# A change to a kernel

A Trainium2 kernel in raw Bass. Each change is traced through the code before it is run; then its result is given, and at the end why.

## The inputs

From the reference program:

~~~python
D_MODEL = 1024
BATCH = 1
SEQ = 256
DEPTH = 2
GDN_HEADS = D_MODEL // 256
GDN_DK = 128
GDN_DV = 128
GDN_CONV = 4
GDN_CHUNK = 64
MOBA_HEADS = D_MODEL // 128
MOBA_DH = 64
MOBA_BLOCK = 256
MOBA_TOPK = 3
MOBA_QCHUNK = 32
ROPE_DIMS = MOBA_DH // 4
ROPE_THETA = 500000.0
GDN_QK_W = GDN_HEADS * GDN_DK
GDN_V_W = GDN_HEADS * GDN_DV
MOBA_W = MOBA_HEADS * MOBA_DH
D_MIX = GDN_V_W + MOBA_W
IN_SPLITS = (GDN_QK_W, GDN_QK_W, GDN_V_W, GDN_HEADS, GDN_HEADS, GDN_V_W, MOBA_W, MOBA_W, MOBA_W)
N_IN = sum(IN_SPLITS)
D_FF = 256 * ((8 * D_MODEL // 3 + 255) // 256)
FFN_CONV = 3
DEEPNORM_ALPHA = (2 * DEPTH) ** 0.25
DEEPNORM_BETA = (8 * DEPTH) ** -0.25
LN_EPS = 1e-5
NORM_EPS = 1e-6
GRID_W = 64
CTX_LEN = 256
N_MIXERS = 2
RET_HEADS = 4
RET_QK_DIM = D_MODEL // RET_HEADS
RET_V_DIM = 2 * D_MODEL // RET_HEADS
RET_CHUNK = 128
NAT_HEAD_DIM = 32
NAT_HEADS = D_MODEL // NAT_HEAD_DIM
NAT_WIN_ROWS = 8
NAT_WIN_COLS = 16
MLP_HIDDEN = 4 * D_MODEL
ROPE_BASE = 10000.0
def setup_inputs(seed=0):
    out = dict(first_inputs(seed))
    for name, value in second_inputs(seed + 1).items():
        if name != "x":
            out[name + "_2"] = value
    return out
def setup_inputs(seed=0):
    import zlib
    import numpy as np
    out = dict(_drawn_inputs(seed))
    spreads = {}
    factors = {'gdn_norm_g': 8.0, 'ffn_conv_b': 8.0, 'ada_b_2': 3.209, 'nat_rpb_2': 64.0}
    for name, (base, spread) in spreads.items():
        noise = np.random.default_rng([zlib.crc32(name.encode()), seed]).standard_normal(out[name].shape)
        drawn = base * np.exp(spread * noise) if base else spread * noise
        out[name] = jnp.asarray(drawn.astype(out[name].dtype))
    for name, factor in factors.items():
        out[name] = (out[name] * factor).astype(out[name].dtype)
    return out
~~~

## The kernel

This version passes the check below. Parts that the changes do not touch are left out, as marked.

~~~python
from contextlib import ExitStack, contextmanager
import concourse.bass as bass
from concourse import mybir
F32 = mybir.dt.float32
F32R = mybir.dt.float32r
ALU = mybir.AluOpType
ACT = mybir.ActivationFunctionType
AX_X = mybir.AxisListType.X
P = 128
D = 1024
KT = D // P
SEQ = 256
NT = SEQ // P
# ... lines 14 to 26 left out
RAW_SLOTS, SPLIT_SLOTS, UNIT = 4, 2, 2048
NEG = -1e30
C_ID, C_TRI, C_BD, C_ONE, C_INC, C_STR, C_M1, C_LEV = (P * i for i in range(8))
# ... lines 30 to 36 left out
C_REV = C_FOLD + 24
C_END = C_REV + P
# ... lines 39 to 124 left out
        self.name, self.eng = name, eng
# ... lines 126 to 133 left out
    def gives(self, sem, by=1):
        self.made[sem] = self.made.get(sem, 0) + by
        return by
    def takes(self, sem, by=1):
        self.used[sem] = self.used.get(sem, 0) + by
        return self._value("used", self.used, sem)
# ... lines 140 to 148 left out
        before = {f"{kind} {sem}": v for kind, counts in kinds for sem, v in counts.items()}
# ... lines 150 to 160 left out
def build(nc, a, out):
    with ExitStack() as ctx:
        held = {}
        def on(name):
            if name not in held:
                held[name] = ctx.enter_context(nc.semaphore(name))
            return held[name]
# ... lines 168 to 170 left out
        cst = sb("cst", [C_END])
        raw = sb("raw", [RAW_SLOTS, UNIT])
        w_hi = sb("w_hi", [SPLIT_SLOTS, UNIT], F32R)
        w_lo = sb("w_lo", [SPLIT_SLOTS, UNIT], F32R)
        xs = sb("xs", [NT, D])
        rows = sb("rows", [3, P])
        par = sb("par", [3, P])
        rows2 = sb("rows2", [2, P])
        par2 = sb("par2", [2, P])
# ... lines 180 to 186 left out
        xt_hi = sb1("xt_hi", [KT, SEQ], F32R)
# ... lines 188 to 201 left out
        a_mat = sa("a_mat", [NT, 512])
# ... lines 203 to 286 left out
        ps = [ctx.enter_context(nc.psum_tensor(f"ps{i}", [P, 512], F32)) for i in range(8)]
        V, A, G, T = nc.vector, nc.scalar, nc.gpsimd, nc.tensor
        ident = cst[:, C_ID:C_ID + P]
        ones = cst[:, C_ONE:C_ONE + P]
        def heads(ap, n):
            return ap.rearrange("p (h c) -> p h c", h=n)
# ... lines 293 to 324 left out
        def split_hi(act):
            s, t = act.unit % RAW_SLOTS, act.unit % SPLIT_SLOTS
            act.unit += 1
            act.eng.wait_ge(on(f"raw_full{s}"), act.takes(f"raw_full{s}", 32))
            if act.started >= SPLIT_SLOTS:
# ... lines 330 to 334 left out
        def split_lo(dve):
            s, t = dve.unit % RAW_SLOTS, dve.unit % SPLIT_SLOTS
            dve.unit += 1
            for h in range(2):
                w = slice(h * UNIT // 2, (h + 1) * UNIT // 2)
                dve.eng.wait_ge(on("w_hi"), dve.takes("w_hi"))
                ins = nc.vector.tensor_tensor(w_lo[:, t, w], raw[:, s, w], w_hi[:, t, w].bitcast(F32), ALU.subtract)
            ins.then_inc(on("w_split"), dve.gives("w_split"))
        def unit_slot(pe):
            t = pe.unit % SPLIT_SLOTS
# ... lines 345 to 355 left out
        def release(pe, bank=7):
            t = (pe.unit - 1) % SPLIT_SLOTS
# ... lines 358 to 391 left out
        def pe_ada(pe, n):
            for _ in range(n):
# ... lines 394 to 402 left out
        def pe_fold(pe):
            for f in range(4):
                ins = T.matmul(ps[3][:, 24 * f:24 * f + 24], ada_row[:, hs(f)], cst[:, C_FOLD:C_FOLD + 24],
# ... lines 406 to 423 left out
            order, rule = rule[:1], rule[1:]
            while rule or att:
                order += rule[:1] + att[:1]
                rule, att = rule[1:], att[1:]
            return order
# ... lines 429 to 461 stand in the diff
                    _, ins = three(ps[7][:, 8 * t:8 * t + 8], xt_hi[:, k, t * P:(t + 1) * P],
                                   xt_lo[:, k, t * P:(t + 1) * P], ab_hi[:, k, :], ab_lo[:, k, :],
# ... lines 464 to 469 stand in the diff
                for j in range(2):
                    rows_product(pe, [[ps[PROJ_BANK[n] + t][:, :]] for t in range(NT)], xt_hi, xt_lo,
                                 range(4 * j, 4 * j + 4), j == 0, j == 1, "proj_ps" if j else None)
                if n == 2:
                    pe.eng.wait_ge(on("tok_out"), pe.takes("tok_out", 2))
# ... lines 475 to 484 left out
            for j in (1, 0):
                if j == 0:
                    pe.eng.wait_ge(on("mix_rule"), pe.takes("mix_rule", 2))
                for c in range(2):
                    if j == 0 and c == 1:
                        rows_by_tile(pe, [ps[6 + t][:, :] for t in range(NT)], xt_hi, xt_lo, range(4), False, True,
                                     sem="y_ps")
                        continue
                    rows_product(pe, [[ps[4 + 2 * c + t][:, :]] for t in range(NT)], xt_hi, xt_lo,
# ... lines 494 to 496 left out
        def pe_step(pe, step):
# ... lines 498 to 506 left out
            elif name == "gsum":
                pe.eng.wait_ge(on("gates"), pe.takes("gates"))
                for t in range(NT):
                    raw_g = gp[:, 16 + 4 * t:20 + 4 * t]
                    T.matmul(ps[7][:, 32 + 4 * t:36 + 4 * t], cst[:, C_TRI:C_TRI + P], raw_g, start=True, stop=True)
                    T.matmul(ps[7][:, 40 + 4 * t:44 + 4 * t], cst[:, C_BD:C_BD + P], raw_g, start=True, stop=True)
# ... lines 513 to 515 left out
                for t in range(NT):
                    for h in range(HG):
                        ins = T.matmul(ps[t][:, hs(h)], dec_y[:, t, hs(h)], cst[:, C_TRI:C_TRI + P],
                                       start=True, stop=True)
                    ins.then_inc(on("grow_ps"), pe.gives("grow_ps"))
            elif name == "kv":
                pe.eng.wait_ge(on("silu"), pe.takes("silu", 6))
                for t in range(NT):
                    for h in range(HG):
                        T.transpose(ps[2 + t][:, hs(h)], qkv[:, 4 + h, t * P:(t + 1) * P], ident)
                    for h in range(HG):
                        ins = T.transpose(ps[4 + 2 * t][:, hs(h)], qkv[:, 8 + h, t * P:(t + 1) * P], ident)
                    ins.then_inc(on("kv_ps"), pe.gives("kv_ps"))
            elif name == "kn":
                for t in range(NT):
                    pe.eng.wait_ge(on("kv_out"), pe.takes("kv_out"))
                    for h in range(HG):
                        ins = T.transpose(ps[2 + t][:, hs(h)], k_tok[:, t, hs(h)], ident)
                    ins.then_inc(on("rule_ps"), pe.gives("rule_ps"))
            elif name == "gram":
                for t in range(NT):
                    pe.eng.wait_ge(on("kn"), pe.takes("kn"))
                    tok = slice(t * P, (t + 1) * P)
                    for h in range(HG):
                        T.matmul(ps[t][:, hs(h)], kn[:, h, tok], kn[:, h, tok], start=True, stop=True)
                    for h in range(HG):
                        ins = T.matmul(ps[2 + t][:, hs(h)], qkv[:, h, tok], kn[:, h, tok], start=True, stop=True)
                    ins.then_inc(on("gram_ps"), pe.gives("gram_ps"))
            elif name == "turn":
                for t in range(NT):
                    pe.eng.wait_ge(on("gram"), pe.takes("gram"))
                    for h in range(HG):
                        T.transpose(ps[t][:, hs(h)], a_mat[:, t, hs(h)], ident)
                    for h in range(HG):
                        ins = T.transpose(ps[2 + t][:, hs(h)], attn[:, t, hs(h)], ident)
                    ins.then_inc(on("rule_ps"), pe.gives("rule_ps"))
            elif name == "y":
                for t in range(NT):
# ... lines 554 to 557 left out
                    for h in range(HG):
                        ins = T.matmul(ps[2 + t][:, hs(h)], m_lev[n % 2][:, t, hs(h)], x_inv[:, t, hs(h)],
                                       start=True, stop=True)
                    ins.then_inc(on("yy_ps"), pe.gives("yy_ps"))
            elif name == "x":
                for t in range(NT):
                    pe.eng.wait_ge(on("yy"), pe.takes("yy"))
                    if n < 5:
                        for h in range(HG):
                            T.matmul(ps[t][:, hs(h)], xt_inv[:, t, hs(h)], dec_y[:, t, hs(h)], start=True, stop=True)
                    for h in range(HG):
                        ins = T.matmul(ps[2 + t][:, hs(h)], dec_y[:, t, hs(h)], xt_inv[:, t, hs(h)],
                                       start=True, stop=True)
                    ins.then_inc(on("xx_ps"), pe.gives("xx_ps"))
            elif name == "uw":
                for t in range(NT):
# ... lines 574 to 576 left out
                    for h in range(HG):
                        T.matmul(ps[2 + t][:, hs(h)], xt_inv[:, t, hs(h)], v_beta[:, t, hs(h)], start=True, stop=True)
                    for h in range(HG):
                        ins = T.matmul(ps[t][:, hs(h)], k_bg[:, t, hs(h)], xt_inv[:, t, hs(h)], start=True, stop=True)
                    ins.then_inc(on("rule_ps"), pe.gives("rule_ps"))
                pe.eng.wait_ge(on("uw"), pe.takes("uw", 2))
            elif name == "ws":
# ... lines 584 to 586 left out
                for h in range(HG):
                    ins = T.matmul(ps[4][half, hs(h)], w_t[:, h, tok], state[:, hs(h)], start=True, stop=True)
                ins.then_inc(on("ws_ps"), pe.gives("ws_ps"))
                for h in range(HG):
                    ins = T.matmul(ps[t][half, hs(h)], qkv[:, h, tok], state[:, hs(h)], start=True, stop=True)
                ins.then_inc(on("os_ps"), pe.gives("os_ps"))
            elif name == "ov":
# ... lines 594 to 596 left out
                if n < N_CHUNKS - 1:
                    for h in range(HG):
                        ins = T.matmul(ps[4][:, hs(h)], k_dec[half, t, hs(h)], a_mat[half, t, hs(h)],
                                       start=True, stop=True)
                    ins.then_inc(on("st_ps"), pe.gives("st_ps"))
                for h in range(HG):
                    ins = T.matmul(ps[2 + t][half, hs(h)], att2[half, 1, t, h * P + lo:h * P + lo + CHUNK],
                                   a_mat[half, t, hs(h)], start=True, stop=True)
                ins.then_inc(on("ov_ps"), pe.gives("ov_ps"))
            elif name == "out":
                pe.eng.wait_ge(on("o_rule"), pe.takes("o_rule"))
                for h in range(HG):
                    ins = T.transpose(ps[n][:, hs(h)], attn[:, n, hs(h)], ident)
                ins.then_inc(on("rule_ps"), pe.gives("rule_ps"))
            elif name == "mt":
# ... lines 612 to 616 left out
                for j in range(4):
                    f = 4 * g + j
                    ins = T.transpose(ps[6][:, hs(j)], qk_tok[:, t, 2 * f:2 * f + 2, :].rearrange("p h d -> p (h d)"),
                                      ident)
# ... lines 621 to 631 left out
            elif name == "mb":
                for b in range(2):
                    pe.eng.wait_ge(on("prob"), pe.takes("prob"))
                    for j in range(3):
                        ins = T.transpose(ps[6 + b][:, hs(j)], pm[:, b, hs(j)], ident)
# ... lines 637 to 646 left out
        def pe_norm(pe, src, bank=4, fold=False):
            if fold:
                pe_fold(pe)
            for t in range(NT):
# ... lines 651 to 653 left out
                for k in range(KT):
                    ins = T.transpose(ps[bank + 2 * t + k // 4][:, hs(k % 4)], src(t)[:, k * P:(k + 1) * P], ident)
                ins.then_inc(on("xnt_ps"), pe.gives("xnt_ps"))
            pe.eng.wait_ge(on("xT"), pe.takes("xT", NT))
        def pe_ffn(pe, l):
            def up(j):
                up_unit(pe, [ps[4 + j % 4][:, 0:SEQ], ps[4 + j % 4][:, SEQ:2 * SEQ]], xt_hi, xt_lo, "up_ps")
# ... lines 661 to 695 left out
        def sp_layer(sp, l):
# ... lines 697 to 710 left out
                fetch(sp, cols_unit(w_up, j * P, D_FF + j * P))
            with sp.turns("up", (FT - 2) // 4) as i:
                for j in range(2, 6):
                    c = i * (4 * P) + j * P
                    fetch(sp, cols_unit(w_up, c, c + D_FF))
# ... lines 716 to 722 stand in the diff
            pool.eng.wait_ge(on("p_step"), pool.given("p_step"))
            def as_rows(v):
                return v.rearrange("(r c) -> r c", c=P)
            r = 0
            for v in ("ln_g_2", "ln_b_2"):
                pool.eng.dma_start(rows2[r:r + 32, 0, :], a[v].rearrange("l n (r c) -> (l n r) c", c=P)).then_inc(
                    on("rows2_in"), pool.gives("rows2_in", 16))
                r += 32
            pool.eng.dma_start(rows2[64:72, 0, :], a["c_2"].rearrange("a (r c) -> (a r) c", c=P)).then_inc(
                on("rows2_in"), pool.gives("rows2_in", 16))
            pool.eng.dma_start(rows2[72:80, 0, :], as_rows(a["c_ctx_2"])).then_inc(
                on("rows2_in"), pool.gives("rows2_in", 16))
            pool.eng.dma_start(rows2[0:96, 1, :], a["ada_b_2"].rearrange("l (r c) -> (l r) c", c=P)).then_inc(
                on("rows2_in"), pool.gives("rows2_in", 16))
# ... lines 737 to 762 left out
        def pool_mixer(pool, l):
# ... lines 764 to 766 left out
            for step in [*EARLY, *mixer_steps()]:
                name, n = step if isinstance(step, tuple) else (step, 0)
                if name == "ss":
                    pool.eng.wait_ge(on("pow_in"), pool.takes("pow_in"))
                    G.tensor_tensor(gp[:, 64:80], gp[:, 64:80],
                                             cst[:, C_MISC:C_MISC + 1].to_broadcast([P, 16]), ALU.pow).then_inc(
                                                 on("pow_out"), pool.gives("pow_out"))
                elif name == "kv":
                    pool.eng.wait_ge(on("gate_x"), pool.takes("gate_x"))
                    for t in range(NT):
                        pool.eng.wait_ge(on("kv_out"), pool.takes("kv_out"))
                        for dst, at in ((k_bg, 112), (k_dec, 120)):
                            ins = G.tensor_tensor(heads(dst[:, t, :], HG), heads(k_tok[:, t, :], HG),
# ... lines 780 to 790 left out
                elif name == "ob":
                    pool.eng.wait_ge(on("pow_in"), pool.takes("pow_in"))
                    at = 176 + 4 * n
                    G.tensor_tensor(gp[:, at:at + 4], gp[:, at:at + 4],
                                             cst[:, C_MISC:C_MISC + 1].to_broadcast([P, 4]), ALU.pow).then_inc(
                                                 on("pow_out"), pool.gives("pow_out"))
        def pool_level(pool, n, t):
            lev = cst[:, C_LEV + n * P:C_LEV + (n + 1) * P]
            G.tensor_tensor(heads(m_lev[n % 2][:, t, :], HG), heads(att2[:, 0, t, :], HG),
                                     over_heads(lev, HG), ALU.mult).then_inc(on("m_lev"), pool.gives("m_lev"))
        def pool_norm(pool):
            for t in range(NT):
                pool.eng.wait_ge(on("pow_in"), pool.takes("pow_in"))
                c = 32 * t + 16
                G.tensor_tensor(small[:, c:c + 1], small[:, c:c + 1],
                                         cst[:, C_MISC:C_MISC + 1], ALU.pow).then_inc(
                                             on("pow_out"), pool.gives("pow_out"))
        def act_copy(dst, src):
            return A.activation(dst, src, ACT.Copy)
# ... lines 810 to 831 stand in the diff
            act.eng.wait_ge(on("par"), act.given("par"))
            for u in range(6):
                act.eng.wait_ge(on("qkv_ps"), act.takes("qkv_ps"))
                b = ps[4 + u % 3] if u % 3 < 2 else ps[0]
                for g in range(2):
# ... lines 837 to 847 left out
            for n in range(4):
                split_hi(act)
                act.eng.wait_ge(on("proj_ps"), act.takes("proj_ps"))
                for t in range(NT):
# ... lines 852 to 854 left out
                    elif n == 3:
                        ins = act_copy(v_tok[:, t, :], src)
                    else:
                        ins = act_copy(qk_tok[:, t, HM * (n - 1):HM * n, :], heads(src, HM))
# ... lines 859 to 862 left out
            for step in mixer_steps():
                if step == ("out", 0):
                    act.eng.wait_ge(on("ada_used"), ADA_UNITS * (l + 1))
                    act_copy(ada_row, ps[5][:, :]).then_inc(on("ada_row"), act.gives("ada_row"))
# ... lines 867 to 869 left out
            for _ in range(3):
                split_hi(act)
        def act_step(act, step):
# ... lines 873 to 895 left out
            elif name == "kn":
                for t in range(NT):
                    act.eng.wait_ge(on("rule_ps"), act.takes("rule_ps"))
                    act_copy(kn[:, :, t * P:(t + 1) * P], heads(ps[2 + t][:, :], HG)).then_inc(
                        on("kn"), act.gives("kn"))
            elif name == "turn":
                for t in range(NT):
                    act.eng.wait_ge(on("rule_ps"), act.takes("rule_ps"))
                    act_copy(att2[:, 0, t, :], ps[t][:, :]).then_inc(on("turn_A"), act.gives("turn_A"))
                    act_copy(att2[:, 1, t, :], ps[2 + t][:, :]).then_inc(on("turn_q"), act.gives("turn_q"))
            elif name == "y":
                for t in range(NT):
                    act.eng.wait_ge(on("yy_ps"), act.takes("yy_ps"))
                    act_copy(dec_y[:, t, :], ps[2 + t][:, :]).then_inc(on("yy"), act.gives("yy"))
            elif name == "uw":
                for t in range(NT):
                    act.eng.wait_ge(on("rule_ps"), act.takes("rule_ps"))
                    act_copy(d_inc[:, t, :], ps[2 + t][:, :]).then_inc(on("a_step"), act.gives("a_step"))
                    act_copy(w_t[:, :, t * P:(t + 1) * P], heads(ps[t][:, :], HG)).then_inc(
                        on("uw"), act.gives("uw"))
            elif name == "out":
                act.eng.wait_ge(on("rule_ps"), act.takes("rule_ps"))
                act_copy(xt_hi[:, 0:HG, n * P:(n + 1) * P], heads(ps[n][:, :], HG)).then_inc(
                    on("o_hi"), act.gives("o_hi"))
            elif name == "mt":
                act.eng.wait_ge(on("att_ps"), act.takes("att_ps"))
                act_copy(qk_t[:, 4 * (n % 2):4 * (n % 2) + 4, (n // 2) * P:(n // 2 + 1) * P],
                                 heads(ps[6][:, :], 4)).then_inc(on("qk_t"), act.gives("qk_t"))
# ... lines 924 to 932 left out
            elif name == "mb":
                for b in range(2):
                    act.eng.wait_ge(on("att_ps"), act.takes("att_ps"))
                    act_copy(pm_t[:, b, :], ps[6 + b][:, 0:3 * P]).then_inc(on("prob_t"), act.gives("prob_t"))
            elif name == "mc":
                for b in range(2):
                    r = slice(DH * b, DH * b + DH)
                    act.eng.wait_ge(on("att_ps"), act.takes("att_ps"))
                    act_copy(xt_hi[r, 4 + n, :], ps[6 + b][r, 0:2 * P]).then_inc(on("a_hi"), act.gives("a_hi"))
        def act_norm(act, hi, bank=4, mods=None):
            for t in range(NT):
                act.eng.wait_ge(on("xnt_ps"), act.takes("xnt_ps"))
                for g in range(2):
                    src = heads(ps[bank + 2 * t + g][:, :], 4)
                    if mods:
                        gain, bias, fine = mods
                        for k in range(4 * g, 4 * g + 4):
                            A.activation(fine[:, t, k, :], ps[4 + 2 * t + g][:, hs(k % 4)], ACT.Identity,
# ... lines 951 to 954 left out
                    act_copy(hi[:, 4 * g:4 * g + 4, t * P:(t + 1) * P], src).then_inc(
                        on("x_hi"), act.gives("x_hi"))
        def act_context(act, t):
            act.eng.wait_ge(on("xnt_ps"), act.takes("xnt_ps"))
            for k in range(KT):
                A.activation(xf1[:, t, k, :], ps[4 + 2 * t + k // 4][:, hs(k % 4)], ACT.Identity,
# ... lines 961 to 963 left out
            act_copy(zt_hi[:, :, t * P:(t + 1) * P], xf1[:, t, :, :]).then_inc(on("c_hi"), act.gives("c_hi"))
        def act_ffn(act, l):
# ... lines 966 to 979 left out
            def up_end(j, f):
                act.eng.wait_ge(on("gated"), act.takes("gated"))
                act_copy(h_hi[:, bass.ds(f, 1), :], hid[:, j % 4, 1:2, :]).then_inc(on("h_hi"), act.gives("h_hi"))
# ... lines 983 to 988 left out
            for n in range(FT // 2):
                split_hi(act)
                if l + 1 == DEPTH:
                    if n == 3:
                        act.eng.wait_ge(on("coef"), act.takes("coef"))
                        act_gates(act, (0, 1))
                    if n in (5, 7):
# ... lines 996 to 1010 stand in the diff
                    on("v_step"), dve.gives("v_step"))
                dve.eng.wait_ge(on("v_step"), dve.given("v_step"))
        def dve_mixer(dve, l):
            dve.eng.wait_ge(on("ab_hi"), dve.takes("ab_hi"))
            V.tensor_tensor(ab_lo[:, :, :], lay[:, 136:200].rearrange("p (k n) -> p k n", n=8),
# ... lines 1016 to 1018 left out
            for u in range(6):
# ... lines 1020 to 1028 left out
                split_lo(dve)
            for n in range(3):
                split_lo(dve)
                split_lo(dve)
# ... lines 1033 to 1036 left out
            for step in mixer_steps():
                dve_step(dve, step)
                if step == ("mt", 0):
                    split_lo(dve)
                    split_lo(dve)
                elif step == ("oc", 1):
                    split_lo(dve)
            for _ in range(2):
                split_lo(dve)
        def dve_step(dve, step):
# ... lines 1047 to 1054 left out
            elif name == "gate":
# ... lines 1056 to 1075 left out
                for half in range(2):
                    tsc(gm[:, :, half, :], two_by(gp[:, 16:24]), cst[:, C_HALF + half:C_HALF + half + 1], None,
                                ALU.mult).then_inc(on("v_step"), dve.gives("v_step"))
                for t in range(NT):
                    ins = tt(heads(dec_y[:, t, :], HG), over_heads(ones, HG),
                             per_head(gp[:, 16 + 4 * t:20 + 4 * t], P), ALU.mult)
                    ins.then_inc(on("v_step" if t == 0 else "gates"), dve.gives("v_step" if t == 0 else "gates"))
                for t in range(NT):
                    tt(heads(silu_z[:, t, :], HG), heads(silu_z[:, t, :], HG), over_heads(lay[:, 8:136], HG),
                               ALU.mult).then_inc(on("v_step"), dve.gives("v_step"))
            elif name == "gsum":
# ... lines 1087 to 1098 left out
                for t in range(NT):
                    dve.eng.wait_ge(on("grow_ps"), dve.takes("grow_ps"))
                    tt(heads(dec_y[:, t, :], HG), heads(ps[t][:, :], HG),
# ... lines 1102 to 1106 left out
                for t in range(NT):
                    dve.eng.wait_ge(on("gate_act"), dve.takes("gate_act"))
                    d = heads(dec_y[:, t, :], HG)
                    tt(heads(d_inc[:, t, :], HG), d, over_heads(cst[:, C_INC:C_INC + P], HG), ALU.mult).then_inc(
                        on("v_step"), dve.gives("v_step"))
                    tt(heads(d_beta[:, t, :], HG), d, over_heads(cst[:, C_STR:C_STR + P], HG), ALU.mult).then_inc(
                        on("v_step"), dve.gives("v_step"))
                    dve.eng.wait_ge(on("v_step"), dve.given("v_step"))
                    tt(heads(d_beta[:, t, :], HG), heads(d_beta[:, t, :], HG),
                               per_head(gp[:, 24 + 4 * t:28 + 4 * t], P), ALU.mult).then_inc(
                                   on("v_step"), dve.gives("v_step"))
            elif name == "kv":
                for t in range(NT):
                    dve.eng.wait_ge(on("kv_ps"), dve.takes("kv_ps"))
                    tt(heads(k_tok[:, t, :], HG), heads(ps[2 + t][:, :], HG),
                               per_head(gp[:, 68 + 8 * t:72 + 8 * t], P), ALU.mult).then_inc(
                                   on("v_step"), dve.gives("v_step"))
                    tt(heads(v_beta[:, t, :], HG), heads(ps[4 + 2 * t][:, :], HG),
                               per_head(gp[:, 24 + 4 * t:28 + 4 * t], P), ALU.mult).then_inc(
                                   on("kv_out"), dve.gives("kv_out"))
            elif name == "gram":
                dve.eng.wait_ge(on("v_step"), dve.given("v_step"))
                for t in range(NT):
                    dve.eng.wait_ge(on("gram_ps"), dve.takes("gram_ps"))
                    tt(a_mat[:, t, :], ps[t][:, :], d_beta[:, t, :], ALU.mult).then_inc(
# ... lines 1132 to 1134 left out
            elif name == "turn":
                dve.eng.wait_ge(on("v_step"), dve.given("v_step"))
                for t in range(NT):
                    id4 = over_heads(ident, HG)
                    xi, xti = heads(x_inv[:, t, :], HG), heads(xt_inv[:, t, :], HG)
                    tt(xi, heads(a_mat[:, t, :], HG), over_heads(cst[:, C_M1:C_M1 + P], HG), ALU.mult).then_inc(
# ... lines 1141 to 1144 left out
                    tt(heads(m_lev[1][:, t, :], HG), heads(att2[:, 0, t, :], HG),
                       over_heads(cst[:, C_LEV + P:C_LEV + 2 * P], HG), ALU.mult).then_inc(
                           on("m_lev"), dve.gives("m_lev"))
                    tt(xti, heads(att2[:, 0, t, :], HG), over_heads(cst[:, C_LEV:C_LEV + P], HG), ALU.mult).then_inc(
# ... lines 1149 to 1161 left out
            elif name == "ws":
# ... lines 1163 to 1167 left out
                tt(a_mat[half, t, :], d_inc[half, t, :], ps[4][half, :], ALU.subtract).then_inc(
                    on("v_new"), dve.gives("v_new"))
            elif name == "ov":
                t, c = n // 2, 144 + 4 * n
                dve.eng.wait_ge(on("os_ps"), dve.takes("os_ps"))
                if n < N_CHUNKS - 1:
# ... lines 1174 to 1177 left out
                    tt(heads(state[:, :], HG), heads(state[:, :], HG), per_head(gp[:, c:c + 4], P), ALU.mult).then_inc(
# ... lines 1179 to 1182 left out
            elif name == "oa":
                t = n
                dve.eng.wait_ge(on("ov_ps"), dve.takes("ov_ps", 2))
                o = heads(attn[:, t, :], HG)
                tt(o, heads(ps[t][:, :], HG), per_head(gp[:, 104 + 4 * t:108 + 4 * t], P), ALU.mult).then_inc(
# ... lines 1188 to 1191 left out
            elif name == "ob":
                t = n
                o = heads(attn[:, t, :], HG)
# ... lines 1195 to 1202 left out
                V.tensor_reduce(r, heads(x_inv[:, t, :], HG), AX_X, ALU.add).then_inc(
# ... lines 1204 to 1206 left out
            elif name == "oc":
                t = n
                o, r = heads(attn[:, t, :], HG), gp[:, 176 + 4 * t:180 + 4 * t]
# ... lines 1210 to 1214 left out
            elif name == "out":
# ... lines 1216 to 1218 left out
                tt(xt_lo[dst], heads(ps[t][:, :], HG), xt_hi[dst].bitcast(F32), ALU.subtract).then_inc(
                    on("mix_rule"), dve.gives("mix_rule"))
            elif name == "mt" and n % 2 == 0:
                t = n // 2
                x1, x2 = qk_tok[:, t, :, 0:8], qk_tok[:, t, :, 8:16]
                cos = over_heads(cst[:, C_COS + 8 * t:C_COS + 8 * t + 8], 2 * HM)
                sin = over_heads(cst[:, C_SIN + 8 * t:C_SIN + 8 * t + 8], 2 * HM)
# ... lines 1226 to 1230 left out
            elif name == "ma":
                for b in range(2):
                    m = 8 * b
                    dve.eng.wait_ge(on("ma_ps"), dve.takes("ma_ps"))
                    tt(pm[:, b, :], ps[6 + b][:, 0:3 * P], cst[:, C_CAUSAL:C_CAUSAL + 3 * P], ALU.add).then_inc(
# ... lines 1236 to 1254 left out
            elif name == "mc":
                for b in range(2):
# ... lines 1257 to 1259 left out
                    tt(xt_lo[r, 4 + n, :], ps[6 + b][r, 0:2 * P], xt_hi[r, 4 + n, :].bitcast(F32),
# ... lines 1261 to 1271 left out
        def dve_norm(dve, halves, n, hi, lo, fine=None, behind_sums=None):
            bank = 4 - 4 * n
            def residual(c, t):
                x = xs[:, t, 512 * c:512 * c + 512]
# ... lines 1276 to 1281 left out
            for t in range(NT):
# ... lines 1283 to 1286 left out
                dve_statistics(dve, xs[:, t, :], t)
# ... lines 1288 to 1291 left out
            for t in range(NT):
                dve.eng.wait_ge(on("pow_out"), dve.takes("pow_out"))
                c = 32 * t
                V.scalar_tensor_tensor(xn1[:, t, :], xs[:, t, :], small[:, c + 12:c + 13], ln_gb[:, n, 0, :],
                                       ALU.subtract, ALU.mult).then_inc(on("v_step"), dve.gives("v_step"))
                dve.eng.wait_ge(on("v_step"), dve.given("v_step"))
                V.scalar_tensor_tensor(xs[:, t, :], xn1[:, t, :], small[:, c + 16:c + 17], ln_gb[:, n, 1, :],
                                       ALU.mult, ALU.add).then_inc(on("xn"), dve.gives("xn"))
            if fine is not None:
                split_lo(dve)
            for t in range(NT):
                for g in range(2):
                    dve.eng.wait_ge(on("x_hi"), dve.takes("x_hi"))
                    x = (slice(None), slice(4 * g, 4 * g + 4), slice(t * P, (t + 1) * P))
                    src = fine[:, t, 4 * g:4 * g + 4, :] if fine is not None else heads(ps[4 - bank + 2 * t + g][:, :], 4)
                    ins = V.tensor_tensor(lo[x], src, hi[x].bitcast(F32), ALU.subtract)
                ins.then_inc(on("xT"), dve.gives("xT"))
            if fine is None:
                split_lo(dve)
        def dve_ffn(dve):
            def up(j, f):
# ... lines 1313 to 1325 left out
                split_lo(dve)
# ... lines 1327 to 1345 left out
            for _ in range(FT // 2 - 1):
                split_lo(dve)
# ... lines 1348 to 1361 left out
        def dve_mods(dve):
            dve.eng.wait_ge(on("mod_raw"), dve.takes("mod_raw", DEPTH))
            for l in range(DEPTH):
                V.tensor_tensor(mod[:, l, :, :], mod[:, l, :, :], per_head(par2[:, 1, 48 * l:48 * l + 48], 2),
                                         ALU.add).then_inc(on("v_step"), dve.gives("v_step"))
                dve.eng.wait_ge(on("v_step"), dve.given("v_step"))
            def ln(i, j):
                c = 8 * (2 * i + j)
                return par2[:, 0, c:c + 8], par2[:, 0, 32 + c:40 + c]
# ... lines 1371 to 1377 left out
        def x_of(t):
            return xc[:, t, :] if t < NT else xs[:, t - NT, :]
        def stream_of(t):
            return 1 if t < NT else 0
        def pe_turned(pe, src, banks, ends_unit=False):
            for k in range(KT):
                ins = T.transpose(ps[banks[k // 4]][:, hs(k % 4)], src[:, k * P:(k + 1) * P], ident)
# ... lines 1385 to 1388 left out
        def act_turned(act, t, banks, n):
# ... lines 1390 to 1394 left out
            for g in range(2):
# ... lines 1396 to 1400 left out
                act_copy(zt_hi[:, 4 * g:4 * g + 4, t * P:(t + 1) * P], fine[:, 4 * g:4 * g + 4, :]).then_inc(
# ... lines 1402 to 1417 left out
        def act_gates(act, streams):
            for s in streams:
                act.eng.wait_ge(on("gate_ps"), act.takes("gate_ps"))
                for j in range(2):
                    act_copy(gate_b[:, s, 512 * j:512 * j + 512], ps[4 + 2 * s + j][:, :]).then_inc(
# ... lines 1423 to 1527 left out
        def pool_powers(pool, tiles):
            for t in tiles:
                pool.eng.wait_ge(on("pow_in"), pool.takes("pow_in"))
                c = 32 * (t % 2) + 16
                G.tensor_tensor(small[:, c:c + 1], small[:, c:c + 1], cst[:, C_MISC:C_MISC + 1], ALU.pow).then_inc(
# ... lines 1533 to 1672 left out
        def act_head(act):
# ... lines 1674 to 1680 left out
            for n in range(2):
                act.eng.wait_ge(on("proj_ps"), act.takes("proj_ps"))
                for f in range(2):
                    act_copy(rqk[:, n, f, 0:SEQ], ps[2 * n + f][:, 0:SEQ]).then_inc(
# ... lines 1685 to 1687 left out
            for t in ALL:
                act_copy(rv[:, t, :], ps[4 + t][:, :]).then_inc(on("rv"), act.gives("rv"))
# ... lines 1690 to 1694 left out
            for t in ALL:
                act.eng.wait_ge(on("rt_ps"), act.takes("rt_ps"))
                act_copy(rt_hi[:, :, t * P:(t + 1) * P], heads(ps[4 + t][:, :], 4)).then_inc(
# ... lines 1698 to 1716 left out
        def dve_head(dve, h, last_head):
# ... lines 1718 to 1801 left out
            for t in ALL:
                dve.eng.wait_ge(on("rt_hi"), dve.takes("rt_hi"))
                x = slice(t * P, (t + 1) * P)
                V.tensor_tensor(rt_lo[:, :, x], heads(ps[4 + t][:, :], 4), rt_hi[:, :, x].bitcast(F32),
                                ALU.subtract).then_inc(on("rt"), dve.gives("rt"))
        def pool_ret(pool):
            with pool.turns("ret", RH):
                pool.eng.wait_ge(on("pow_in"), pool.takes("pow_in"))
                G.tensor_tensor(r_stat[:, :, 8], r_stat[:, :, 8],
                                         cst[:, C_MISC:C_MISC + 1].to_broadcast([P, 4]), ALU.pow).then_inc(
# ... lines 1812 to 1886 left out
        def act_mlp(act, tiles):
            streams = sorted({stream_of(t) for t in tiles})
            n_tok = len(tiles) * P
            def step(what, b, c):
                for j in range(2):
                    if what == "up":
# ... lines 1893 to 1897 left out
                        for f in range(2):
                            act.eng.wait_ge(on("hm"), act.takes("hm"))
                            act_copy(hh_hi[:, b, 2 * j + f, 0:n_tok], hm[:, 2 * j + f, 0:n_tok]).then_inc(
# ... lines 1901 to 1907 left out
        def dve_mlp(dve, tiles):
            n_tok = len(tiles) * P
            streams = sorted({stream_of(t) for t in tiles})
            def step(what, b, c):
                if c is last_down:
                    return
                for j in range(2):
                    if what == "up":
# ... lines 1916 to 1921 left out
                        split_lo(dve)
# ... lines 1923 to 1927 left out
                    else:
                        dve.eng.wait_ge(on("y_add"), dve.given("y_add"))
                        dve_add(dve, j, tiles, down_banks(j, tiles))
                        split_lo(dve)
# ... lines 1932 to 1969 left out
        def pool_nat(pool):
# ... lines 1971 to 1974 left out
            for f in range(NF):
# ... lines 1976 to 1985 left out
                for h in range(4):
                    ins = G.tensor_tensor(nb_win[:, b, h, :, :], nb_win[:, b, h, :, :],
                                          over_heads(cst[:, C_NAT:C_NAT + GRID_W], 6), ALU.add)
# ... lines 1989 to 2003 left out
        def pe_nat(pe):
# ... lines 2005 to 2031 left out
            def turned(g):
                pe.eng.wait_ge(on("n_diag"), g + 1)
                for h in range(4):
# ... lines 2035 to 2037 left out
                    for k in range(4):
                        ins = T.matmul(ps[T_BANK[i % 3]][:, hs(k)], npr[:, g % 3, h, hs(k)], nd[:, g % 2, h, :],
# ... lines 2040 to 2071 left out
        def act_nat(act):
            for c in range(2):
# ... lines 2074 to 2078 left out
                for t in ALL:
                    act_copy(nv[:, t, 512 * c:512 * c + 512], ps[4 * c + t][:, :]).then_inc(
# ... lines 2081 to 2095 left out
            def take(g, h):
                act.eng.wait_ge(on("nt_ps"), 4 * g + h + 1)
                act_copy(npt[g % 2][:, h, :, :], heads(ps[T_BANK[(4 * g + h) % 3]][:, :], 4)).then_inc(
                    on("n_pt_act"), act.gives("n_pt_act"))
            for g in range(GROUPS + 4):
                if g >= 4 and g % 2:
                    f = (g - 4) // 2
                    act.eng.wait_ge(on("no_ps"), act.takes("no_ps"))
                    act_copy(nt_hi[:, f, :], ps[7][:, 0:SEQ]).then_inc(on("nt_hi"), act.gives("nt_hi"))
# ... lines 2105 to 2114 left out
            for _ in range(4):
# ... lines 2116 to 2118 left out
        def dve_nat(dve):
            split_lo(dve)
            split_lo(dve)
            split_lo(dve)
            dve.eng.wait_ge(on("zs_new"), dve.takes("zs_new", len(ALL)))
            for f in range(NF):
                split_lo(dve)
# ... lines 2126 to 2140 left out
            def take(g, h):
                dve.eng.wait_ge(on("nt_ps"), 4 * g + h + 1)
                V.tensor_copy(npt[g % 2][:, h, :, :], heads(ps[T_BANK[(4 * g + h) % 3]][:, :], 4)).then_inc(
                    on("n_pt_dve"), dve.gives("n_pt_dve"))
            def diagonals(g):
# ... lines 2146 to 2148 left out
                V.tensor_tensor(nd[:, g % 2, :, :], over_heads(cst[:, C_REV:C_REV + P], 4),
                                per_head(nsm[:, g % 3, 8:12], P), ALU.mult).then_inc(
                                    on("n_diag"), dve.gives("n_diag"))
            for g in range(GROUPS + 4):
# ... lines 2153 to 2167 left out
                if g == GROUPS:
                    split_lo(dve)
            for _ in range(2):
                split_lo(dve)
            dve.eng.wait_ge(on("gate_b"), dve.takes("gate_b", 2))
            open_hh(dve)
            for c in range(2):
# ... lines 2175 to 2177 left out
                if c == 0:
                    split_lo(dve)
            for t in LAT:
                dve_normal(dve, t)
            for t in LAT:
                dve_turned(dve, t)
            split_lo(dve)
        block = ctx.enter_context(nc.Block())
# ... lines 2186 to 2193 stand in the diff
            sp_mlp(sp, 0)
            sp_nat(sp)
            sp_mlp(sp, 1)
            for t in range(NT):
                sp.eng.wait_ge(on("x_out"), sp.takes("x_out"))
                eng.dma_start(out.rearrange("b (t p) d -> p (b t) d", p=P)[:, t, :], xs[:, t, :]).then_inc(
                    on("stored"), sp.gives("stored", 16))
            sp.eng.wait_ge(on("stored"), sp.given("stored"))
        @block.gpsimd
        def _(eng):
# ... lines 2204 to 2209 stand in the diff
                if l + 1 < DEPTH:
                    pool_params(pool, l + 1)
                pool_norm(pool)
                if l + 1 == DEPTH:
                    eng.dma_start(xc0[:, :, :], a["ctx_2"].rearrange("b (t p) d -> p (b t) d", p=P)).then_inc(
# ... lines 2215 to 2236 left out
        def _(eng):
            act = Lane("scalar", eng)
            act_start(act)
            for l in range(DEPTH):
                act_mixer(act, l)
                act.eng.wait_ge(on("fold_ps"), act.takes("fold_ps"))
                act_copy(mod[:, l, :, :].rearrange("p (g f) s -> p g f s", f=4),
                         ps[3][:, 0:96].rearrange("p (f g s) -> p g f s", f=4, s=2)).then_inc(
                             on("mod_raw"), act.gives("mod_raw"))
                act_norm(act, xt_hi, 0)
                act_ffn(act, l)
                if l + 1 < DEPTH:
                    act_norm(act, xt_hi)
# ... lines 2250 to 2254 left out
            act_mlp(act, ALL)
            act_norm4(act, (4, 5))
            act_nat(act)
            act_mlp(act, LAT)
        @block.vector
# ... lines 2260 to 2266 stand in the diff
                if l + 1 == DEPTH:
                    dve_mods(dve)
                dve_ffn(dve)
                if l + 1 < DEPTH:
                    dve_norm(dve, 1, 1, xt_hi, xt_lo)
# ... lines 2272 to 2284 left out
            dve_mlp(dve, LAT)
            dve_final(dve)
        @block.tensor
        def _(eng):
            pe = Lane("tensor", eng)
# ... lines 2290 to 2296 stand in the diff
                pe_ffn(pe, l)
                if l + 1 < DEPTH:
                    pe_norm(pe, lambda t: xs[:, t, :])
            pe_ret(pe)
            pe_mlp(pe, 0, ALL)
# ... lines 2302 to 2314 left out
def kernel(**inputs):
# ... lines 2316 to 2319 left out
    arrays["table_1"], arrays["table_2"] = constants()
# ... lines 2321 to 2323 left out
~~~

## The check

Each version is built for the chip and then run in the instruction-level simulator with its race detector on. The run must end, and the outputs must be finite and agree with the reference within bounds. A version can fail by a data race, a semaphore race, a deadlock, NaN or inf, wrong values, a read of memory that it has not written, or a refusal by the build. The simulator fills memory that was never written with NaN and refuses most reads of bytes that still belong to an earlier tile. The race detector takes semaphore waits and drains, with what follows from them, as order. Queue order serves between TensorE's matmuls and transposes, except in the row-tile case below; on another engine it does not order a compute instruction's write after an earlier compute instruction's read, whatever the distance. It also counts as data races, when nothing orders them, two engines on one PSUM bank and 32-partition quadrant, reads included; two matmuls from different row tiles of one tiling mode into one bank and quadrant; and two Pool instructions in which different Q7 cores both read or both write the same 16 partitions, the cores being counted from each operand's start partition. A wait on an engine's compute instruction covers its earlier compute instructions. Most reads of SBUF or PSUM bytes last written under another tensor's name are refused, padding included.

## Change 1, to the kernel above

~~~diff
--- before.py
+++ after.py
@@ -429,33 +429,42 @@
         def hs(h):
             return slice(h * P, (h + 1) * P)
         def pe_start(pe):
-            pe.eng.wait_ge(on("cst_in"), pe.takes("cst_in", 16))
-            pe.eng.wait_ge(on("rows2_in"), pe.takes("rows2_in", 80))
-            for n in range(2):
-                ins = T.transpose(ps[6][:, hs(n)], rows2[:, n, :], ident)
-            ins.then_inc(on("par2_ps"), pe.gives("par2_ps"))
-            pe.eng.wait_ge(on("x_in"), pe.takes("x_in", 16))
+            pe.eng.wait_ge(on("warm"), pe.takes("warm"))
+            pe_warm(5)
+            pe.eng.wait_ge(on("ident_in"), pe.takes("ident_in", 16))
             for t in range(NT):
+                pe.eng.wait_ge(on(f"x_in{t}"), pe.takes(f"x_in{t}", 16))
                 for k in range(KT):
                     ins = T.transpose(ps[2 * t + k // 4][:, hs(k % 4)], xs[:, t, k * P:(k + 1) * P], ident)
-            ins.then_inc(on("x0_ps"), pe.gives("x0_ps"))
+                ins.then_inc(on("x0_ps"), pe.gives("x0_ps"))
+            pe_warm(4)
+        def pe_warm(n):
+            for _ in range(n):
+                T.matmul(ps[6][:, :], a_mat[:, 0, 0:P], a_mat[:, 0, :], start=True, stop=True)
         def pe_params(pe):
             pe.eng.wait_ge(on("rows_in"), pe.takes("rows_in", 16 * 8))
             for n in range(3):
                 ins = T.transpose(ps[6][:, hs(n)], rows[:, n, :], ident)
             ins.then_inc(on("par_ps"), pe.gives("par_ps"))
+        def pe_params2(pe):
+            pe.eng.wait_ge(on("rows2_in"), pe.takes("rows2_in", 80))
+            for n in range(2):
+                ins = T.transpose(ps[7][:, hs(n)], rows2[:, n, :], ident)
+            ins.then_inc(on("par2_ps"), pe.gives("par2_ps"))
         def pe_mixer(pe, l):
             for u in range(6):
                 if u >= 3:
                     pe.eng.wait_ge(on("conv"), pe.takes("conv"))
+                if u == 3 and l == 0:
+                    pe.eng.wait_ge(on("cs_in"), pe.takes("cs_in"))
                 b = ps[4 + u % 3] if u % 3 < 2 else ps[0]
                 if u == 0 and l == 0:
                     pe.eng.wait_ge(on("x0"), pe.takes("x0", 4))
                 up_unit(pe, [b[:, 0:SEQ], b[:, SEQ:2 * SEQ]], xt_hi, xt_lo, "qkv_ps")
                 if u == 0:
+                    pe_params(pe)
                     if l == 0:
-                        pe.eng.wait_ge(on("par2"), pe.takes("par2"))
-                    pe_params(pe)
+                        pe_params2(pe)
             pe.eng.wait_ge(on("ab_split"), pe.takes("ab_split"))
             for t in range(NT):
                 for k in range(KT):
@@ -464,6 +473,8 @@
                                    k == 0, k == KT - 1)
             ins.then_inc(on("ab_ps"), pe.gives("ab_ps"))
             pe.eng.wait_ge(on("conv"), pe.takes("conv", 3))
+            if l == 0:
+                pe.eng.wait_ge(on("cst_in"), pe.takes("cst_in", 16))
             for n in range(4):
                 if n == 3:
                     pe.eng.wait_ge(on("tok_out"), pe.takes("tok_out", 2))
@@ -716,7 +727,6 @@
             for j in range(FT // 2):
                 fetch(sp, rows_unit(w_down, 2 * j, 0, n_k=2, width=D))
         def pool_start(pool):
-            pool.eng.dma_start(cst[:, :], a["table_1"]).then_inc(on("cst_in"), pool.gives("cst_in", 16))
             G.memset(rows[:, :, :], 0.0).then_inc(on("p_step"), pool.gives("p_step"))
             G.memset(rows2[:, :, :], 0.0).then_inc(on("p_step"), pool.gives("p_step"))
             G.memset(cs[:, :, :], 0.0).then_inc(on("cs_zero"), pool.gives("cs_zero"))
@@ -810,22 +820,25 @@
         def act_start(act):
             act.started = 0
             act.used["w_used"] = 1
+            for t in range(NT):
+                act.eng.wait_ge(on("x0_ps"), act.takes("x0_ps"))
+                for g in range(2):
+                    act_copy(xt_hi[:, 4 * g:4 * g + 4, t * P:(t + 1) * P], heads(ps[2 * t + g][:, :], 4)).then_inc(
+                        on("start_hi"), act.gives("start_hi"))
             for _ in range(SPLIT_SLOTS):
                 split_hi(act)
+        def act_params2(act):
             act.eng.wait_ge(on("par2_ps"), act.takes("par2_ps"))
-            act_copy(par2[:, :, :], ps[6][:, 0:2 * P]).then_inc(on("par2"), act.gives("par2"))
+            act_copy(par2[:, :, :], ps[7][:, 0:2 * P]).then_inc(on("par2"), act.gives("par2"))
             act.eng.wait_ge(on("par2"), act.given("par2"))
             act.eng.wait_ge(on("cs_zero"), act.takes("cs_zero"))
             A.activation(cs[:, :, 22:24], par2[:, 0, 64:80].rearrange("p (n k) -> p k n", n=2), ACT.Silu).then_inc(
                 on("cs_in"), act.gives("cs_in"))
-            act.eng.wait_ge(on("x0_ps"), act.takes("x0_ps"))
-            for t in range(NT):
-                for g in range(2):
-                    act_copy(xt_hi[:, 4 * g:4 * g + 4, t * P:(t + 1) * P], heads(ps[2 * t + g][:, :], 4)).then_inc(
-                        on("start_hi"), act.gives("start_hi"))
         def act_mixer(act, l):
             act.eng.wait_ge(on("par_ps"), act.takes("par_ps"))
             act_copy(par[:, :, :], ps[6][:, 0:3 * P]).then_inc(on("par"), act.gives("par"))
+            if l == 0:
+                act_params2(act)
             act.eng.wait_ge(on("lay_in"), act.takes("lay_in", 64))
             act_copy(ab_hi[:, :, :], lay[:, 136:200].rearrange("p (k n) -> p k n", n=8)).then_inc(
                 on("ab_hi"), act.gives("ab_hi"))
@@ -996,15 +1009,16 @@
                         act_context(act, (n - 5) // 2)
         def dve_start(dve):
             dve.eng.sem_inc(on("w_split"), RAW_SLOTS)
-            for _ in range(SPLIT_SLOTS):
-                split_lo(dve)
-            dve.eng.wait_ge(on("x0_ps"), dve.takes("x0_ps"))
+            V.memset(a_mat[:, 0, :], 0.0).then_inc(on("warm"), dve.gives("warm"))
             for t in range(NT):
+                dve.eng.wait_ge(on("x0_ps"), dve.takes("x0_ps"))
                 for g in range(2):
                     dve.eng.wait_ge(on("start_hi"), dve.takes("start_hi"))
                     x = (slice(None), slice(4 * g, 4 * g + 4), slice(t * P, (t + 1) * P))
                     V.tensor_tensor(xt_lo[x], heads(ps[2 * t + g][:, :], 4), xt_hi[x].bitcast(F32),
                                             ALU.subtract).then_inc(on("x0"), dve.gives("x0"))
+            for _ in range(SPLIT_SLOTS):
+                split_lo(dve)
         def taps(dve, dst, src, weights):
             for d, w in enumerate(weights, 1):
                 V.scalar_tensor_tensor(dst[:, d:SEQ], src[:, 0:SEQ - d], w, dst[:, d:SEQ], ALU.mult, ALU.add).then_inc(
@@ -2186,8 +2200,11 @@
         @block.sync
         def _(eng):
             sp = Lane("sync", eng)
-            eng.dma_start(xs[:, :, :], a["x"].rearrange("b (t p) d -> p (b t) d", p=P)).then_inc(
-                on("x_in"), sp.gives("x_in", 16))
+            eng.dma_start(cst[:, C_ID:C_ID + P], a["table_1"][:, C_ID:C_ID + P]).then_inc(
+                on("ident_in"), sp.gives("ident_in", 16))
+            for t in range(NT):
+                eng.dma_start(xs[:, t, :], a["x"].rearrange("b (t p) d -> p (b t) d", p=P)[:, t, :]).then_inc(
+                    on(f"x_in{t}"), sp.gives(f"x_in{t}", 16))
             for l in range(DEPTH):
                 sp_layer(sp, l)
             sp_ret(sp)
@@ -2204,6 +2221,7 @@
             pool = Lane("gpsimd", eng)
             pool_start(pool)
             pool_params(pool, 0)
+            eng.dma_start(cst[:, P:C_END], a["table_1"][:, P:C_END]).then_inc(on("cst_in"), pool.gives("cst_in", 16))
             for l in range(DEPTH):
                 pool_mixer(pool, l)
                 pool_gains(pool, l)
@@ -2260,7 +2278,8 @@
         def _(eng):
             dve = Lane("vector", eng)
             dve_start(dve)
-            dve.eng.wait_ge(on("x_in"), dve.takes("x_in", 16))
+            for t in range(NT):
+                dve.eng.wait_ge(on(f"x_in{t}"), dve.takes(f"x_in{t}", 16))
             for l in range(DEPTH):
                 dve_mixer(dve, l)
                 dve_norm(dve, 2, 0, xt_hi, xt_lo)
@@ -2290,7 +2309,6 @@
             pe.used["w_split"] = RAW_SLOTS
             pe.released, pe.atom = False, 0
             pe_start(pe)
-            pe.eng.wait_ge(on("cs_in"), pe.takes("cs_in"))
             for l in range(DEPTH):
                 pe_mixer(pe, l)
                 pe_norm(pe, lambda t: xs[:, t, :], 0, fold=True)
~~~

### Trace

1. Hunks in order.
- `pe_start`: drops the `cst_in`, `rows2_in` and `x_in` waits. It adds a `warm` wait, 5 dummy matmuls into `ps[6]`, an `ident_in` wait, a wait and a `x0_ps` increment per tile (banks 0 to 3), and 4 more dummies. New `pe_params2` writes `ps[7]`.
- `pe_mixer`: `cs_in` wait at u = 3, `pe_params` then `pe_params2` after u = 0, `cst_in` wait before the projections.
- `pool_start`: the table DMA leaves. It returns after `pool_params(pool, 0)` with columns P to C_END.
- `act_start`: the `xt_hi` copies move ahead of two `split_hi`; par2 and cs work becomes `act_params2` on `ps[7]`, called in `act_mixer` at l = 0.
- `dve_start`: memset of `a_mat[:, 0, :]`, then `x0`, then two `split_lo`.
- Sync: identity DMA (`ident_in`) and two x DMAs (`x_in0`, `x_in1`). The Vector body waits for both; the PE body loses its `cs_in` wait.

2. Are the dummy matmuls legal and initialised? Both operands lie in `a_mat[:, 0, :]`: stationary 128 columns, moving 512, float32, one 2 KiB bank out. `V.memset(a_mat[:, 0, :], 0.0)` writes all 512 columns under that name and increments `warm`; PE waits for 1. Each matmul has `start=True, stop=True`. Nobody reads the zeros in `ps[6]`. The next writer in the printed order is `pe_params` on the same PE queue. The Trainium skill says matmuls start and complete in program order, so the write order stands. The later DVE write to `a_mat` in "gram" waits for `gram_ps`, a later PE instruction, so the dummy reads are behind it. Closed.

3. The start-up counts. t = 0: PE waits `x_in0` at 16, transposes eight blocks into banks 0 and 1, and `x0_ps` becomes 1. t = 1 fills banks 2 and 3, giving 2. ACT waits 1, copies banks 0 and 1 (`start_hi` 1, 2), waits 2, copies banks 2 and 3 (3, 4). DVE waits `x0_ps` 1 and `start_hi` 1 before reading bank 0, then 2, 3 and 4 for the others. Does ACT share a bank with DVE? DVE's read of each bank follows ACT's completion on it, and ACT has moved to another bank. PE fills banks 2 and 3 or 6 meanwhile. `x0` reaches 4, which is what PE takes before unit 0, so the rewrite of `ps[0]` at u = 2 is also behind all readers.

4. Identity data. `cst[:, C_ID:C_ID + P]` is columns 0 to 127, loaded whole by one DMA; `ident_in` reaches 16 and PE waits 16. The transposes of x, rows and rows2 use only `ident`. The second DMA writes columns 128 to C_END, so the two destinations are disjoint. Each x tile has its own semaphore, as the Trainium skill asks for DMAs in flight together. Closed.

5. Is there a cycle? DVE memset waits for nothing; PE then needs only DMAs; ACT needs `x0_ps`; DVE needs `start_hi`. ACT then splits units 0 and 1, DVE finishes them, and PE can run u = 0. ACT enters `act_mixer` and waits `par_ps`, which PE gives after u = 0. `act_params2` waits `par2_ps`, given right after, and `cs_zero` from Pool. Unit 2 needs ACT's next `split_hi`, after that work. At u = 3 PE waits `conv` and `cs_in`; ACT gives `cs_in` without needing u = 3. Five rows2 DMAs of 16 give the 80 awaited. No cycle is visible; Pool's `cst` DMA waits on nothing from PE in the printed lines.

6. `ps[7]` as the home of par2. PE transposes both blocks into it (columns 0 to 255), ACT copies them after `par2_ps`. The next printed PE write to bank 7 is the `ab` product. Does anything hold it? The path is: ACT copy, `par2`, ACT's own wait, Silu, `cs_in`, PE's wait at u = 3, then u = 3 to 5, then `ab`. The copy has therefore finished. `par_ps` and `par2_ps` use different banks, so ACT's read of `ps[6]` may overlap PE's write of `ps[7]` harmlessly.

7. One place remains there: `def release(pe, bank=7):`. Its body is left out. If it writes bank 7 at u = 1 or 2, that would meet ACT's read of `ps[7]`. The printed lines do not show whether it does so during these units, so this stays an open risk and not a finding.

8. `cs` itself. It is zeroed by Pool (`cs_zero`), filled by ACT, and PE's wait now stands at u = 3. The bodies that read it, `pe_ada` and its callers, are partly left out; the printed order up to u = 3 has no PE read of `cs`. `par2` on DVE is read in `dve_mods`, after `mod_raw`, which ACT gives long after its par2 copy.

9. The rest of `cst`. PE formerly waited for `cst_in` at the very start, and every other engine was ordered through PE. Now the wait stands only after the `ab` product, so `ab_ps` no longer implies the table. Can DVE's "gate" (`C_HALF`, `ones`) read too early? DVE does 2 splits in `dve_start`, 6 in the u loop and 6 in the n loop: units 0 to 13, of which 6 to 13 are the projections. With two split slots, unit 8 needs unit 6 released, and unit 6 is a projection after PE's `cst_in` wait. So once the split of unit 8 is done, DVE is behind the table. `for step in mixer_steps():` comes after all 14, and so does anything in the left-out lines 1033 to 1036 if they follow the splits. The chain is w_hi from ACT, which waits on PE's slot release.

10. Pool's table reads. The printed "ss" and "ob" reads come after `pow_in`. The lines making the first `pow_in` are left out, but DVE's steps follow step 9's splits. PE's own reads in "gsum" follow its `cst_in` wait. Pool's masks in `pool_level` and the norm exponent in `pool_norm` come later still. Whether the u-loop lines 1020 to 1028 read `cst` is not shown; the printed `taps` takes its weights as arguments.

11. Counts removed with the blocks. `cst_in` still has 16 given and 16 taken. PE no longer takes `par2`, while ACT waits for the given value, so nothing expects PE. The single `x_in` is replaced at its printed readers, PE and DVE. `x0_ps` goes from 1 to 2, and both its readers take twice. DVE's first residual access to `xs` still follows both x DMAs.

12. Weighing. No certain fault was met. The riskiest new access is ACT's read of par2 from `ps[7]`, closed for printed writers by `pe.eng.wait_ge(on("cs_in"), pe.takes("cs_in"))` at u = 3; the unseen `release` body is the remaining doubt, which would be a bank conflict. The second risk, early `cst` reads, closes through the slot release of unit 6. The forecast is a pass.

Verdict before the run: it passes the check (chance of passing: 68 in 100).

### Result

The version passed the check. It also gave the right result on a Trainium2 chip.

## Why change 1 passed

A near version failed with a semaphore race:

~~~text
SemaphoreRace: PE (I-6783) waits for semaphore $101 x_in >= 16, which can be met by SP (I-53) (incremented it to 16) and also by SP (I-54) (incremented it to 32): on hardware the wait may pass after either.
~~~

From that version to this one:

~~~diff
--- before.py
+++ after.py
@@ -434,5 +434,5 @@
             pe.eng.wait_ge(on("ident_in"), pe.takes("ident_in", 16))
             for t in range(NT):
-                pe.eng.wait_ge(on("x_in"), pe.takes("x_in", 16))
+                pe.eng.wait_ge(on(f"x_in{t}"), pe.takes(f"x_in{t}", 16))
                 for k in range(KT):
                     ins = T.transpose(ps[2 * t + k // 4][:, hs(k % 4)], xs[:, t, k * P:(k + 1) * P], ident)
@@ -456,4 +456,6 @@
                 if u >= 3:
                     pe.eng.wait_ge(on("conv"), pe.takes("conv"))
+                if u == 3 and l == 0:
+                    pe.eng.wait_ge(on("cs_in"), pe.takes("cs_in"))
                 b = ps[4 + u % 3] if u % 3 < 2 else ps[0]
                 if u == 0 and l == 0:
@@ -2203,5 +2205,5 @@
             for t in range(NT):
                 eng.dma_start(xs[:, t, :], a["x"].rearrange("b (t p) d -> p (b t) d", p=P)[:, t, :]).then_inc(
-                    on("x_in"), sp.gives("x_in", 16))
+                    on(f"x_in{t}"), sp.gives(f"x_in{t}", 16))
             for l in range(DEPTH):
                 sp_layer(sp, l)
@@ -2277,5 +2279,6 @@
             dve = Lane("vector", eng)
             dve_start(dve)
-            dve.eng.wait_ge(on("x_in"), dve.takes("x_in", 16))
+            for t in range(NT):
+                dve.eng.wait_ge(on(f"x_in{t}"), dve.takes(f"x_in{t}", 16))
             for l in range(DEPTH):
                 dve_mixer(dve, l)
~~~

The easiest place to break is the split load of x. The sync queue now issues two DMAs, one per tile, and both can be in flight together. The skill's DMA page says the SDMA engines finish independently, so two in-flight DMAs on one semaphore can fill the first count before the first tile has landed. It asks for one semaphore per in-flight slot.

The near version had both DMAs increment `on("x_in")`, and PE waited there per tile. The message names this: PE (I-6783) waits for `x_in >= 16`, which SP (I-53) or SP (I-54) can meet. Here `on(f"x_in{t}")` with `sp.gives(f"x_in{t}", 16)` gives each tile its own count, and PE waits with `pe.takes(f"x_in{t}", 16)`, so 16 on one semaphore can come only from that tile's DMA. Vector waits on both before it enters `dve_mixer`. The deciding rule comes from the message and is backed by that skill page.

The near version also lacked the `cs_in` wait at u = 3; its message does not concern that, and no printed run tests it alone.

The trace in hindsight. The forecast was right. Step 4 decided it: "Each x tile has its own semaphore", which is exactly what the near version lacked (its `ident_in` wait was already there); step 11 followed the replacement to the PE and Vector waits. Recounted: `x0_ps` 2, `start_hi` 4, `x0` 4, rows2 five DMAs of 16 making 80, Vector splits 2 + 6 + 6 = 14. Step 7 left `release` with `bank=7` open, step 8 the unseen readers of `cs`, step 10 the unseen Vector lines. The pass settles for this build and checker that none gives a reported fault; the separate chip run was right. Step 12 ranked the `ps[7]` read first, while the near run shows the x semaphores were the sharper risk.

To carry over. When one load is split into several DMAs so that work can start on the first piece, check that each piece waited for alone while others are in flight has its own semaphore and that every engine that waited on the old one now waits on all the pieces it needs.
